# A change to a kernel

A Trainium2 kernel in raw Bass. Each change is traced through the code before it is run; then its result is given, and at the end why.

## The inputs

From the reference program:

~~~python
D_MODEL = 1024
BATCH = 1
SEQ = 256
DEPTH = 1
HEAD_DIM = 64
N_HEADS_NA = 8
N_HEADS_DIL = 8
D_NA = N_HEADS_NA * HEAD_DIM
D_DIL = N_HEADS_DIL * HEAD_DIM
D_MIX = D_NA + D_DIL
GRID_W = 64
NA_ROWS_MAX = 8
NA_COLS = 16
DIL_CONFIGS = ((128, 1), (512, 4), (2048, 16))
Q_BLOCK = 128
PEER_HEADS = 8
PEER_NKEYS = 128
PEER_N = PEER_NKEYS * PEER_NKEYS
PEER_DKEY = 256
PEER_TOPK = 16
PEER_TOKEN_BLOCK = 128
EPS = 1e-6
DEPTH_2 = 2
D_MIX_2 = D_MODEL
GLA_HEADS = 4
GLA_DK = 64
GLA_DV = 128
GLA_WIDTH = GLA_HEADS * GLA_DV
GLA_KEY_WIDTH = GLA_HEADS * GLA_DK
GLA_GATE_RANK = 16
GLA_GATE_TEMP = 16.0
GLA_CHUNK = 64
MLA_HEADS = 4
MLA_NOPE = 128
MLA_ROPE = 64
MLA_QK = MLA_NOPE + MLA_ROPE
MLA_DV = 128
MLA_WIDTH = MLA_HEADS * MLA_DV
MLA_Q_RANK = 256
MLA_KV_RANK = 128
ROPE_THETA = 10000.0
IN_SPLITS = (GLA_KEY_WIDTH, GLA_KEY_WIDTH, GLA_WIDTH, GLA_GATE_RANK, GLA_WIDTH,
             MLA_Q_RANK, MLA_KV_RANK, MLA_ROPE, MLA_WIDTH)
D_IN = sum(IN_SPLITS)
def setup_inputs(seed=0):
    out = dict(first_inputs(seed))
    for name, value in second_inputs(seed + 1).items():
        if name != "x":
            out[name + "_2"] = value
    return out
def setup_inputs(seed=0):
    import zlib
    import numpy as np
    out = dict(_drawn_inputs(seed))
    spreads = {}
    factors = {'norm1_g': 2.939,
     'out_norm_na_g': 3.858,
     'out_norm_dil_g': 3.702,
     'b_gla_gate_2': 8.0,
     'gla_norm_g_2': 4.926,
     'mla_q_norm_g_2': 8.0,
     'mla_kv_norm_g_2': 8.0,
     'q_head_g_2': 8.0,
     'k_head_g_2': 8.0}
    for name, (base, spread) in spreads.items():
        noise = np.random.default_rng([zlib.crc32(name.encode()), seed]).standard_normal(out[name].shape)
        drawn = base * np.exp(spread * noise) if base else spread * noise
        out[name] = __import__('jax').numpy.asarray(drawn.astype(out[name].dtype))
    for name, factor in factors.items():
        out[name] = (out[name] * factor).astype(out[name].dtype)
    return out
~~~

## The kernel

This version passes the check below. Parts that the changes do not touch are left out, as marked.

~~~python
from contextlib import ExitStack
import numpy as np
import concourse.bass as bass
from concourse import mybir
ALU = mybir.AluOpType
ACT = mybir.ActivationFunctionType
F32 = mybir.dt.float32
BF16 = mybir.dt.bfloat16
U32 = mybir.dt.uint32
I32 = mybir.dt.int32
AX = mybir.AxisListType
P = 128
S = 256
NT = S // P
D = 1024
KD = D // P
EPS = 1e-6
NEG = 1e30
HD = 64
NH = 16
GRID_W = 64
ROWS = S // GRID_W
RPB_R, RPB_C = 15, 31
PH = 8
NKEY = 128
TOPK = 16
SLOTS = PH * TOPK
GROUP = 8
NG = NT * SLOTS // GROUP
PIECES = NT * PH // 2
GPP = NG // PIECES
LAYERS = 2
GH, GDK, GDV, GCH = 4, 64, 128, 64
GATE_TEMP = 16.0
MH, NOPE, ROPE, MDV = 4, 128, 64, 128
QK = NOPE + ROPE
QR, KVR = 256, 128
D_IN = 2512
LR = 16
O_V, O_LR, O_GG, O_C, O_MG = 512, 1024, 1040, 1552, 2000
CW = QR + KVR + ROPE
CONST = {}
# ... lines 43 to 47 left out
NCONST = _at
def shape_constants():
    c = np.zeros((P, NCONST), np.float32)
    def put(name, value):
        a, b = CONST[name]
        c[:, a:b] = value
# ... lines 54 to 67 left out
    d = np.abs(q - k)
    count = (d <= 64).astype(int) + (d % 4 == 0) + (d % 16 == 0)
    logc = np.log(np.maximum(count, 1).astype(np.float64))
    slopes = 2.0 ** (-(np.arange(8) + 1.0))
# ... lines 72 to 74 left out
class Banks:
    def __init__(self):
        self.uses = [0] * 8
        self.jobs = {}
        self.next = 0
        self.base = None
    def plan(self, name, bank=None):
        if bank is None:
            bank, self.next = self.next, (self.next + 1) % 6
        self.jobs[name] = (bank, self.uses[bank], self.base is not None)
        self.uses[bank] += 1
    def start_layer(self):
        self.base = list(self.uses)
    def end_layer(self):
        self.per_layer = [u - b for u, b in zip(self.uses, self.base)]
    def before(self, name, layer):
        bank, n, in_layer = self.jobs[name]
        return bank, (layer * self.per_layer[bank] + n if in_layer else n)
ADA = [2, 3, 0, 1] + list(range(4, 12))
# ... lines 94 to 125 left out
def router_schedule():
    return [("pq", 0), ("sc", 0, 0), ("pq", 1), ("pq", 2), ("pq", 3)] + [
        ("sc", t, ch) for ch in range(4) for t in range(NT) if (t, ch) != (0, 0)]
def y_schedule():
    out = [("ada", 10), ("oT", 1)]
    for t in range(NT):
        out += [("half", ch, t, 1) for ch in range(2)]
    return out
def mla_schedule():
    out = []
    for h in range(MH + 2):
        if h < MH:
            out.append(("ms", h))
        if 1 <= h <= MH:
            out.append(("mPT", h - 1))
        if h >= 2:
            out.append(("mPV", h - 2))
        if h == MH:
            out.append(("cT2", 0))
    return out
def plan_banks():
# ... lines 147 to 172 left out
        elif kind in ("nab", "ada", "S", "PT"):
# ... lines 174 to 180 left out
    for job in router_schedule():
        if job[0] == "pq":
            if job[1] == 0:
                for t in range(NT):
# ... lines 185 to 251 left out
class Chain:
    def __init__(self, eng, sem):
        self.eng, self.sem, self.n, self.turn = eng, sem, 0, None
    def step(self, ins):
        ins.then_inc(self.sem, 1)
        self.n += 1
    def wait(self):
        self.eng.wait_ge(self.sem, self.n if self.turn is None else self.turn * self.per + self.n)
    def link(self, ins):
        self.step(ins)
        self.wait()
    def loop(self, turn, per):
        self.turn, self.per, self.from_ = turn, per, self.n
    def end_loop(self, turns):
        assert self.n - self.from_ == self.per, (self.n - self.from_, self.per)
        self.n, self.turn = self.from_ + self.per * turns, None
def program(nc, x, c, ada_w, ada_b, norm1_g, w_in, na_rpb, out_norm_na_g, out_norm_dil_g, w_out, norm2_g,
            peer_wq, peer_subkeys, peer_u, peer_v, final_g, positions_2, norm_g_2, w_in_2, w_gla_gate_up_2,
            b_gla_gate_2, gla_norm_g_2, mla_q_norm_g_2, w_uq_2, mla_kv_norm_g_2, w_ukv_2, q_head_g_2,
            k_head_g_2, w_out_2, shape_const, dil_bias_const, out):
    ctx = ExitStack()
    with ctx:
        def sb(name, shape, dt=F32):
            return ctx.enter_context(nc.sbuf_tensor(name, shape, dt))
        def sem(name):
            return ctx.enter_context(nc.semaphore(name))
        banks = plan_banks()
        bank = [ctx.enter_context(nc.psum_tensor(f"bank{i}", [P, 512], F32)) for i in range(8)]
        wring = sb("wring", [P, 4, 4096])
        xrow = sb("xrow", [P, NT, D])
        hrow = sb("hrow", [P, NT, D])
        hT = sb("hT", [P, KD, S])
        modb = sb("modb", [P, 6, D])
        gains = sb("gains", [P, 3, D])
        R = sb("R", [P, 16384])
        vec_rows = sb("vec_rows", [24, P])
        vec = sb("vec", [P, 24])
        gain1 = sb("gain1", [P, KD])
        shift1 = sb("shift1", [P, KD])
        start = sb("start", [P, 640])
        pT = sb("pT", [P, 2, 512])
        const = sb("const", [P, NCONST - 640])
        skrow = sb("skrow", [P, 2, P])
        skT = sb("skT", [P, 2, P])
        ids = sb("ids", [P, NT * SLOTS], U32)
        gates = sb("gates", [P, NT * SLOTS])
        rope = sb("rope", [P, NT, 2, ROPE // 2])
        small = sb("small", [P, 256])
        def region(at, *shape, dt=F32):
            n = int(np.prod(shape))
            v = R[:, at:at + n] if dt == F32 else R[:, at:at + n].bitcast(dt)
            names = "abcd"[:len(shape)]
            return v if len(shape) == 1 else v.rearrange(
                f"p ({' '.join(names)}) -> p {' '.join(names)}", **dict(zip(names[1:], shape[1:])))
        kept = ["ident", "segment", "same_chunk", "causal", "inv_freq", "iota"]
        at_const, where = 0, {}
        for name in kept:
            a, b = CONST[name]
            where[name] = const[:, at_const:at_const + b - a]
            at_const += b - a
        ident, segment, causal, inv_freq, iota = (where[n] for n in ("ident", "segment", "causal", "inv_freq", "iota"))
        same_chunk = where["same_chunk"].bitcast(U32)
        first_sums = region(0, 4, 2, 512)
        ada_sum = [modb[:, 0, 0:512], modb[:, 0, 512:1024], modb[:, 1, 512:1024]]
        junk1 = modb[:, 1, 0:512].bitcast(BF16)
        bias = region(0, NH, NT, S)
        qkT = region(8192, 16, S)
        vrow = region(12288, NT, D)
        flip = start[:, 0:P]
        na_window = start[:, P:640].rearrange("p (t s) -> p t s", t=NT)
        na_raw = [hrow[:, :, :].rearrange("p a b -> p (a b)").rearrange("p (h s) -> p h s", h=8), region(14336, 8, S)]
# ... lines 323 to 325 left out
        pqT = region(0, 16, S)
        scores = region(4096, PIECES, 4, NKEY)
        one_piece = region(8192, 4, NKEY)
        cand = region(8704, 2, TOPK * TOPK)
        hit = region(9216, 4, TOPK, TOPK)
        top_v = region(10240, 2, 2, TOPK)
        top_i = region(10304, 2, 2, TOPK, dt=U32)
        best_v = region(10368, 2, TOPK)
        best_j = region(10400, 2, TOPK, dt=U32)
        best_ab = region(10432, 2, 2, TOPK, dt=U32)
        picked = region(10496, 2, 2, TOPK)
        shifted = region(10560, 2, TOPK)
        ytmp = region(14336, 2, 512)
        urow = wring[:, 0:2, :].rearrange("p a (b d) -> p (a b) d", d=D)
        vgat = wring[:, 2:4, :].rearrange("p a (b d) -> p (a b) d", d=D)
        diag = hT[:, :, :].rearrange("p a b -> p (a b)").rearrange("p (s m) -> p s m", m=P)
        zeros = pT[:, 0, 0:P]
        ones = gates[:, 0:P]
        M = modb[:, :, :].rearrange("p a b -> p (a b)")
        def mod_region(at, *shape):
            n = int(np.prod(shape))
            names = "abcd"[:len(shape)]
            return M[:, at:at + n].rearrange(
                f"p ({' '.join(names)}) -> p {' '.join(names)}", **dict(zip(names[1:], shape[1:])))
# ... lines 350 to 370 left out
        knT = region(9088, MH, S)
        qrT = region(10112, 2, S)
        krT = region(10624, 2, S)
        mT = region(11136, 2, 384)
        mE = region(11904, 2, 384)
        mPT = pT[:, :, 0:384]
        silu_g = region(12672, NT, 512)
        silu_m = region(13696, NT, 512)
        wide = region(14720, 768)
        kpe = region(15488, NT, ROPE)
        kpr = region(15616, NT, ROPE)
        gains2 = gains[:, 1:3, :].rearrange("p a b -> p (a b)")
        g_in, g_gla, g_q, g_kv = gains2[:, 0:1024], gains2[:, 1024:1152], gains2[:, 1152:1408], gains2[:, 1408:1536]
        g_qh, g_kh = gains2[:, 1536:1728], gains2[:, 1728:1920]
        def col(a, n=1):
            return small[:, a:a + n]
        cT, csil = col(0, 8), col(8, 8)
        ss, rstd = col(16, 16), col(32, 16)
        accmin = col(48, 4)
        rsum = small[:, 56:88].rearrange("p (t h) -> p t h", t=NT)
        rinv = small[:, 88:104].rearrange("p (t h) -> p t h", t=NT)
        bgate = col(104, 2)
        posf = col(106, 2)
        posi = small[:, 108:110].bitcast(I32)
        a8 = small[:, 112:128].rearrange("p (b s) -> p b s", b=2)
        g8 = small[:, 128:144].rearrange("p (b s) -> p b s", b=2)
        w8 = small[:, 144:160].rearrange("p (b s) -> p b s", b=2)
        idu = small[:, 160:176].bitcast(U32).rearrange("p (b s) -> p b s", b=2)
        idv = small[:, 176:192].bitcast(U32).rearrange("p (b s) -> p b s", b=2)
        decay = small[:, 192:200].rearrange("p (a c) -> p a c", a=2)
        ssh, rstdh = col(200, 24), col(224, 24)
        eps = col(248)
        minus_half = col(249)
        gsum = small[:, 208:224]
        ssg = col(240, 8)
        w_landed = [sem(f"w_landed{i}") for i in range(4)]
        bank_full = [sem(f"bank_full{i}") for i in range(8)]
        bank_free = [sem(f"bank_free{i}") for i in range(8)]
        x_landed, c_landed, const_landed, gains_landed = sem("x_landed"), sem("c_landed"), sem("const_landed"), sem("gains_landed")
        ident_landed, vec_landed = sem("ident_landed"), sem("vec_landed")
        first_half_landed = [sem(f"first_half_landed{i}") for i in range(4)]
        hT_modulated = sem("hT_modulated")
        squares_ready = sem("squares_ready")
        inv_rms_ready = sem("inv_rms_ready")
        heads_ready = sem("heads_ready")
        adab_landed, rpb_landed, dil_landed, sk_landed = sem("adab_landed"), sem("rpb_landed"), sem("dil_landed"), sem("sk_landed")
        fing_landed, gains2_landed = sem("fing_landed"), sem("gains2_landed")
        act_step, dve_step, pool_step = sem("act_step"), sem("dve_step"), sem("pool_step")
        consts_set = sem("consts_set")
        silu_ready = sem("silu_ready")
        ada_summed = sem("ada_summed")
        ang_ready = sem("ang_ready")
        rope_ready = sem("rope_ready")
        rstd_ready = sem("rstd_ready")
        rows_ready = sem("rows_ready")
        masked_ready = sem("masked_ready")
# ... lines 427 to 430 left out
        gate_exp = sem("gate_exp")
        ids_ready = sem("ids_ready")
        u_landed = [sem(f"u_landed{i}") for i in range(GROUP)]
        v_landed = [sem(f"v_landed{i}") for i in range(GROUP)]
        u_free = sem("u_free")
        gelu_ready = sem("gelu_ready")
# ... lines 437 to 447 left out
        def claim(pe, job, l=None):
            b, n = banks.before(job, l)
            if l is not None or n > 0:
                pe.wait_ge(bank_free[b], n)
            return bank[b]
        def full(ins, job):
            ins.then_inc(bank_full[banks.jobs[job][0]], 1)
        def await_full(eng, job, l=None):
            b, n = banks.before(job, l)
            eng.wait_ge(bank_full[b], n + 1)
            return bank[b]
        def free(ins, job):
            ins.then_inc(bank_free[banks.jobs[job][0]], 1)
        def drained(eng, job, l=None):
            b, n = banks.before(job, l)
            eng.wait_ge(bank_free[b], n + 1)
        def wait_alone(eng):
            eng.sem_inc(waits_passed, 1)
        def quad(ap):
            return ap.rearrange("p (a b) -> p a b", a=4)
        def chunk_dram(w, l, a, b):
            return w[l, :, a:b].rearrange("(k p) n -> p k n", p=P)
        W1 = []
        for job in ([("ada", i) for i in range(4)]
                    + [("qk", 0, 1), ("qk", 1, 1), ("ada", 4), ("v", 2, 1), ("qk", 3, 1), ("ada", 5), ("ada", 6),
                       ("qk", 4, 1), ("ada", 7), ("v", 5, 1), ("ada", 8), ("ada", 9), ("y", 0, 1), ("y", 1, 1),
                       ("pq", 0, 1), ("ada", 10), ("ada", 11), ("pq", 1, 1), ("pq", 2, 1), ("pq", 3, 1)]):
            w = {"ada": ada_w, "qk": w_in, "v": w_in, "y": w_out, "pq": peer_wq}[job[0]]
            W1.append((w, 512 * (ADA[job[1]] if job[0] == "ada" else job[1]), job))
        W1_AT = {job: n for n, (_, _, job) in enumerate(W1)}
        CPL = 8
        W1_USES = len(W1) // 4
        def slot512(n):
            return wring[:, n % 4, :].rearrange("p (k m) -> p k m", k=KD)
        def weights1(pe, job):
            n = W1_AT[job]
            pe.wait_ge(w_landed[n % 4], 16 * (n // 4 + 1))
            return slot512(n)
        DMAS2 = [1, 2, 1, 2, 1, 1, 1, 1]
        def landed2(eng, n, l):
            s = n % 4
            per = 16 * (DMAS2[s] + DMAS2[s + 4])
            here = 16 * sum(DMAS2[j] for j in range(s, n + 1, 4))
            eng.wait_ge(w_landed[s], l * per + 16 * W1_USES + here)
            return wring[:, s, :]
# ... lines 493 to 495 left out
        def _(sp):
# ... lines 497 to 508 left out
            def layer_chunk(n, l):
                dst, s = wring[:, n % 4, :], w_landed[n % 4]
                if n == 3:
                    sp.dma_start(dst[:, 0:1536].rearrange("p (k m) -> p k m", k=2),
                                 w_uq_2[l].rearrange("(k p) n -> p k n", p=P)).then_inc(s, 16)
                    sp.dma_start(dst[:, 1536:2560], w_ukv_2[l]).then_inc(s, 16)
                elif n == 1:
                    d = dst.rearrange("p (k m) -> p k m", k=KD)
                    sp.dma_start(d[:, :, 0:LR], chunk_dram(w_in_2, l, O_LR, O_LR + LR)).then_inc(s, 16)
                    sp.dma_start(d[:, :, LR:LR + CW], chunk_dram(w_in_2, l, O_C, O_C + CW)).then_inc(s, 16)
                else:
                    w, a = {0: (w_in_2, 0), 2: (w_in_2, O_V), 4: (w_in_2, O_GG), 5: (w_in_2, O_MG),
                            6: (w_out_2, 0), 7: (w_out_2, 512)}[n]
                    sp.dma_start(dst.rearrange("p (k m) -> p k m", k=KD), chunk_dram(w, l, a, a + 512)).then_inc(s, 16)
            sp.wait_ge(u_free, NG * GROUP)
            sp.wait_ge(v_free, NG * GROUP - 6)
            for n in range(4):
                if n == 2:
                    sp.wait_ge(v_free, NG * GROUP)
                layer_chunk(n, 0)
            with sp.Fori(0, LAYERS - 1) as l:
                for n in range(4, CPL):
                    await_full(sp, LAST2[n - 4], l)
# ... lines 532 to 542 left out
        def _(pool):
# ... lines 544 to 549 left out
            for t in range(NT):
                for g in range(2):
                    drained(pool, ("xT", t, g))
            for r in range(ROWS):
                pb, qt = 64 * (r % 2), r // 2
                for kr in range(ROWS):
                    src = bass.AP(na_rpb.tensor, (kr - r + 7) * RPB_C - 48, [[1, 64], [RPB_R * RPB_C, 8], [1, 64]])
                    pool.dma_start(na_raw[qt][pb:pb + 64, :, kr * GRID_W:(kr + 1) * GRID_W], src).then_inc(rpb_landed, 16)
            for i in range(2):
                await_full(pool, ("adac", i))
            pool.dma_start(gains[:, 0, :], final_g.partition_broadcast(P)).then_inc(fing_landed, 16)
            pool.dma_start(bias[:, 8:16, :, :].rearrange("p h t s -> p (h t s)"), dil_bias_const).then_inc(dil_landed, 16)
            pool.dma_start(gains[:, 2, 0:512], out_norm_na_g[0].partition_broadcast(P)).then_inc(gains_landed, 16)
            pool.dma_start(gains[:, 2, 512:1024], out_norm_dil_g[0].partition_broadcast(P)).then_inc(gains_landed, 16)
            pool.dma_start(gains[:, 1, :], norm2_g[0].partition_broadcast(P)).then_inc(gains_landed, 16)
            pool.dma_start(skrow[:, :, :], peer_subkeys[0].rearrange("s n d -> n s d")).then_inc(sk_landed, 16)
            def load_gains(l):
                at = 0
                for g, n in ((norm_g_2, 1024), (gla_norm_g_2, 128), (mla_q_norm_g_2, 256), (mla_kv_norm_g_2, 128),
                             (q_head_g_2, QK), (k_head_g_2, QK)):
                    pool.dma_start(gains2[:, at:at + n], g[l].partition_broadcast(P)).then_inc(gains2_landed, 16)
                    at += n
                pool.dma_start(bgate, b_gla_gate_2[l].rearrange("(a p) -> p a", p=P), allow_slow_non_contiguous=True).then_inc(gains2_landed, 16)
                pool.dma_start(up[0:LR, :, :], w_gla_gate_up_2[l].rearrange("k (a m) -> k a m", a=2)).then_inc(gains2_landed, 16)
            def gather(dst, table, index, landed):
                wait_alone(pool)
                pool.indirect_dma_start(dst, None, table, bass.IndirectOffsetOnAxis(index, 0)).then_inc(landed, 16)
            def stage_ids(dst, n):
                wait_alone(pool)
                chain.link(pool.tensor_copy(dst, ids[:, bass.ds(n * GROUP, GROUP)] if not isinstance(n, int)
                                            else ids[:, n * GROUP:(n + 1) * GROUP]))
            def u_rows(n, s, b, first=False):
                if not first:
                    pool.wait_ge(u_free, (n - 1) * GROUP + s + 1)
                gather(urow[:, s, :], peer_u[0], idu[:, b, s:s + 1], u_landed[s])
            def v_rows(n, s, b, first=False):
                if not first:
                    pool.wait_ge(v_free, (n - 1) * GROUP + s + 1)
                gather(vgat[:, s, :], peer_v[0], idv[:, b, s:s + 1], v_landed[s])
            def piece(n, k, first=False, last=False):
                for b in range(GPP):
                    more = not (last and b == GPP - 1)
                    if more:
                        if b == GPP - 1:
                            pool.wait_ge(ids_ready, k + 2)
                        stage_ids(idu[:, (b + 1) % 2, :], n + b + 1)
                    stage_ids(idv[:, b % 2, :], n + b)
                    for s in range(GROUP):
                        if more:
                            u_rows(n + b + 1, s, (b + 1) % 2)
                        if first and b == 0 and s % (GROUP // 2) == 0:
                            await_full(pool, ("pq", 2 + s // (GROUP // 2), 1))
                        v_rows(n + b, s, b % 2, first and b == 0)
            def inverse_rms(n, *norms):
                pool.wait_ge(squares_ready, n)
                wait_alone(pool)
                for sums, _, dim in norms:
                    chain.step(pool.tensor_scalar(sums, sums, 1.0 / dim, EPS, ALU.mult, ALU.add))
                chain.wait()
                wait_alone(pool)
                for sums, dst, _ in norms:
                    chain.step(pool.tensor_tensor(dst, sums, minus_half.to_broadcast([P, sums.shape[-1]]), ALU.pow))
                chain.wait()
                pool.sem_inc(inv_rms_ready, 1)
            for g in range(2):
                inverse_rms(g + 1, (ss[:, 2 * g:2 * g + 2], rstd[:, 2 * g:2 * g + 2], 512))
            for t in range(NT):
                inverse_rms(3 + t, (ss[:, t:t + 1], rstd[:, t:t + 1], D))
            pool.wait_ge(rows_ready, 4 * NT)
            load_gains(0)
            pool.wait_ge(ids_ready, 1)
            stage_ids(idu[:, 0, :], 0)
            for s in range(GROUP):
                if s == 0:
                    pool.wait_ge(ada_summed, 12)
                if s == GROUP // 2:
                    await_full(pool, ("pq", 1, 1))
                u_rows(0, s, 0, first=True)
            piece(0, 0, first=True)
            with pool.Fori(1, PIECES - 1) as k:
                chain.loop(k - 1, 2 * GPP)
                piece(k * GPP, k)
                chain.end_loop(PIECES - 2)
            piece(NG - GPP, PIECES - 1, last=True)
            inverse_rms(5, (ss[:, 1:2], rstd[:, 1:2], D))
            def layer(l, last=False):
                inverse_rms(l * 5 + 6, (ss[:, 5:6], rstd[:, 5:6], D))
                inverse_rms(l * 5 + 7, (ss[:, 6:8], rstd[:, 6:8], QR), (ss[:, 8:10], rstd[:, 8:10], KVR))
                inverse_rms(l * 5 + 8, (ssh[:, 0:16], rstdh[:, 0:16], QK))
                inverse_rms(l * 5 + 9, (ssg, ssg, GDV))
                if not last:
                    pool.wait_ge(gains2_used, l + 1)
                    load_gains(l + 1)
                    inverse_rms(l * 5 + 10, (ss[:, 4:5], rstd[:, 4:5], D))
            for l in range(LAYERS):
                layer(l, l == LAYERS - 1)
        @block.scalar
        def _(act):
            chain = Chain(act, act_step)
            act.dma_start(cT, c[0].rearrange("(k p) -> p k", p=P), allow_slow_non_contiguous=True).then_inc(c_landed, 16)
            a, b = CONST["ident"]
            act.dma_start(ident, shape_const[:, a:b]).then_inc(ident_landed, 16)
            act.dma_start(xrow[:, :, :], x[0].rearrange("(t p) d -> p t d", p=P)).then_inc(x_landed, 16)
            act.dma_start(vec_rows[0:16, :], ada_b[0, 0:2 * D].rearrange("(k p) -> k p", p=P)).then_inc(vec_landed, 16)
            act.dma_start(vec_rows[16:24, :], norm1_g[0].rearrange("(k p) -> k p", p=P)).then_inc(vec_landed, 16)
            for name in kept[1:]:
                a, b = CONST[name]
                act.dma_start(where[name], shape_const[:, a:b]).then_inc(const_landed, 16)
            a, b = CONST["flip"]
            act.dma_start(flip, shape_const[:, a:b]).then_inc(const_landed, 16)
            a, b = CONST["na_window"]
            act.dma_start(na_window.rearrange("p t s -> p (t s)"), shape_const[:, a:b]).then_inc(const_landed, 16)
            act.dma_start(posi, positions_2[0].rearrange("(t p) -> p t", p=P), allow_slow_non_contiguous=True).then_inc(const_landed, 16)
            def squares(srcs, cols, junk=junk1):
                for src, i in zip(srcs, cols):
                    w = int(np.prod(src.shape[1:]))
                    chain.link(act.activation(junk[:, 0:w], src, ACT.Square, accum_out=ss[:, i:i + 1]))
                act.sem_inc(squares_ready, 1)
            def rms(srcs, dim, cols, junk=junk1):
                for src, i in zip(srcs, cols):
                    w = int(np.prod(src.shape[1:]))
                    chain.link(act.activation(junk[:, 0:w], src, ACT.Square, accum_out=ss[:, i:i + 1]))
                a, b = cols[0], cols[-1] + 1
                chain.link(act.activation(ss[:, a:b], ss[:, a:b], ACT.Ln, scale=1.0 / dim, bias=eps))
                act.activation(rstd[:, a:b], ss[:, a:b], ACT.Exp, scale=-0.5).then_inc(rstd_ready, 1)
# ... lines 675 to 679 left out
            def evac_T(kind, l=None, tiles=range(NT), groups=range(2)):
                for t in tiles:
                    for g in groups:
                        pb = await_full(act, (kind, t, g), l)
                        free(act.activation(hT[:, 4 * g:4 * g + 4, t * P:(t + 1) * P], quad(pb[:, :]), ACT.Copy), (kind, t, g))
            def ada_out(i):
                n = ADA[i]
                pb = await_full(act, ("ada", i))
                free(act.activation(modb[:, n // 2, (n % 2) * 512:(n % 2 + 1) * 512], pb[:, :], ACT.Copy), ("ada", i))
# ... lines 689 to 692 left out
            def evac_qk(n, j):
                pb = await_full(act, ("qk", n, j))
                i = {0: 0, 1: 4, 3: 8, 4: 12}[n] + 2 * j
                free(act.activation(qkT[:, i:i + 2, :].rearrange("p a b -> p (a b)"), pb[:, :], ACT.Copy,
                                    scale=-HD ** -0.5 if n in (0, 3) else 1.0), ("qk", n, j))
            def evac_v(n, t):
                pb = await_full(act, ("v", n, t))
                a = 0 if n == 2 else 512
                free(act.activation(vrow[:, t, a:a + 512], pb[:, :], ACT.Copy), ("v", n, t))
            def norm_heads(g):
                act.wait_ge(heads_ready, g + 1)
                squares([hrow[:, t, g * 512:(g + 1) * 512] for t in range(NT)], [2 * g, 2 * g + 1])
            def evac_oT(g):
                for t in range(NT):
                    pb = await_full(act, ("oT", t, g))
                    free(act.activation(hT[:, 4 * g:4 * g + 4, t * P:(t + 1) * P], quad(pb[:, :]), ACT.Copy), ("oT", t, g))
            for job in front_schedule():
# ... lines 710 to 713 left out
                elif kind == "v":
                    for t in range(NT):
                        evac_v(h, t)
                elif kind == "block" and job[2] % 2 == 1:
                    evac_qk(h, job[2] // 2)
                elif kind == "v tile":
# ... lines 720 to 742 left out
            def exponentials_of_gates(k):
                act.wait_ge(softmax_shift, k + 1)
                wait_alone(act)
                act.activation(shifted, shifted, ACT.Exp).then_inc(gate_exp, 1)
            def peer_group(n, b, first=False):
                act.wait_ge(u_free, (n + 1) * GROUP)
                act.activation(g8[:, b, :], a8[:, b, :], ACT.Gelu).then_inc(gelu_ready, 1)
                act.wait_ge(weights_ready, n + 1)
                for s in range(GROUP):
                    if not first:
                        act.wait_ge(v_free, (n - 2) * GROUP + s + 1)
                    act.activation(diag[:, b * GROUP + s, :], ident, ACT.Copy, scale=w8[:, b, s:s + 1]).then_inc(diag_ready, 1)
            for job in router_schedule():
                if job[0] == "pq":
                    ch = job[1]
                    for j in range(2):
                        pb = await_full(act, ("pq", ch, j))
                        i = 4 * ch + 2 * j
                        free(act.activation(pqT[:, i:i + 2, :].rearrange("p a b -> p (a b)"), pb[:, :], ACT.Copy), ("pq", ch, j))
                        if (ch, j) == (3, 1):
                            peer_group(0, 0, first=True)
                    if ch == 1:
                        exponentials_of_gates(0)
                else:
                    _, t, g = job
                    pb = await_full(act, job)
                    free(act.activation(scores[:, 4 * t + g, :, :].rearrange("p a b -> p (a b)"), pb[:, :], ACT.Copy), job)
            def piece(k, first=False, last=False):
                for b in range(GPP):
                    if not (first and b == 0):
                        peer_group(k * GPP + b, b % 2, first and b < 2)
                    if b == (2 if first else 1) and not last:
                        exponentials_of_gates(k + 1)
            def norm_after(t):
                act.wait_ge(x_ready, NT + 2 * t + 1)
                if t == 0:
                    rms([xrow[:, t, :]], D, [t])
                else:
                    squares([xrow[:, t, :]], [t])
            piece(0, first=True)
            with act.Fori(1, PIECES // NT) as k:
                piece(k)
            piece(PIECES // NT)
            norm_after(0)
            act.wait_ge(x_ready, NT + 2)
            rms([xrow[:, 0, :]], D, [4])
            with act.Fori(PIECES // NT + 1, PIECES - 1) as k:
                piece(k)
            piece(PIECES - 1, last=True)
            evac_T("zT", 0, [0])
            norm_after(1)
            def layer(l, last=False):
                act.wait_ge(x_ready, l * NT + NT * 3)
                squares([xrow[:, 1, :]], [5], junk)
                evac_T("zT", l, [1])
                for t in range(NT):
# ... lines 799 to 802 left out
                    if t == 0:
                        for j in range(2):
                            pb = await_full(act, ("gqk", j), l)
                            dst = (gqT, gkT)[j]
                            free(act.activation(dst.rearrange("p a b -> p (a b)"), pb[:, :], ACT.Copy,
                                                scale=GDK ** -0.5 if j == 0 else 1.0), ("gqk", j))
                pb = await_full(act, ("lr",), l)
# ... lines 810 to 816 left out
                def values(t):
                    pb = await_full(act, ("gv", t), l)
                    free(act.activation(gv[:, t, :], pb[:, :], ACT.Copy), ("gv", t))
# ... lines 820 to 828 left out
                def decays():
                    act.wait_ge(dve_to_act, l * 2 + 1)
                    act.activation(eb.rearrange("p a b -> p (a b)"), bcum.rearrange("p a b -> p (a b)"), ACT.Exp,
                                   scale=1.0 / GATE_TEMP).then_inc(exp_gate, 1)
                    act.activation(ki.rearrange("p a b -> p (a b)"), bcum.rearrange("p a b -> p (a b)"), ACT.Exp,
                                   scale=-1.0 / GATE_TEMP).then_inc(exp_gate, 1)
                    act.wait_ge(dve_to_act, l * 2 + 2)
                    act.activation(ke.rearrange("p a b -> p (a b)"), ke.rearrange("p a b -> p (a b)"), ACT.Exp,
                                   scale=1.0 / GATE_TEMP).then_inc(exp_gate, 1)
# ... lines 838 to 864 left out
                values(1)
                for kind, dst in (("gg", silu_g), ("mg", silu_m)):
                    for t in range(NT):
                        pb = await_full(act, (kind, t), l)
                        free(act.activation(dst[:, t, :], pb[:, :], ACT.Silu), (kind, t))
                        if kind == "mg" and t == 0:
                            for odd in range(2):
                                pb = await_full(act, ("go", odd), l)
# ... lines 873 to 878 left out
                for t in range(NT):
                    for kind, dst in (("qnT", qnT), ("knT", knT)):
                        pb = await_full(act, (kind, t), l)
                        free(act.activation(dst[:, :, t * P:(t + 1) * P], quad(pb[:, :]), ACT.Copy), (kind, t))
                for kind, dst in (("qrT",  qrT), ("krT", krT)):
                    pb = await_full(act, (kind,), l)
                    free(act.activation(dst.rearrange("p a b -> p (a b)"), pb[:, :], ACT.Copy), (kind,))
# ... lines 886 to 907 left out
        def _(pe):
            def transpose_tile(kind, t, rows_before, l=None):
                pe.wait_ge(rows_ready, rows_before + t + 1)
                for g in range(2):
                    pb = claim(pe, (kind, t, g), l)
                    for j in range(4):
                        a = (4 * g + j) * P
                        last = pe.transpose(pb[:, j * P:(j + 1) * P], hrow[:, t, a:a + P], ident)
                    full(last, (kind, t, g))
            def tile_products(kind, jobs, w, t, l=None):
                for g in range(2):
                    drained(pe, (kind, t, g), l)
                for j, job in enumerate(jobs):
                    pb = claim(pe, job, l) if t == 0 else bank[banks.jobs[job][0]]
                    for i in range(2):
                        a, o = (2 * j + i) * P, i * S + t * P
                        for k in range(KD):
                            last = pe.matmul(pb[:, o:o + P], w[:, k, a:a + P], hT[:, k, t * P:(t + 1) * P],
                                             start=k == 0, stop=k == KD - 1)
                    if t == NT - 1:
                        full(last, job)
            def rows_product(job, w, n, t, l=None, k0=0, wcol=0):
                pb = claim(pe, job, l)
                for k in range(KD):
                    last = pe.matmul(pb[:, 0:n], hT[:, k, t * P:(t + 1) * P], w[:, k, wcol:wcol + n], start=k == 0, stop=k == KD - 1)
                full(last, job)
            def columns_block(job, w, j, i, modulated=False):
                pb = claim(pe, job) if i == 0 else bank[banks.jobs[job][0]]
                a = (2 * j + i) * P
                for k in range(KD):
                    if modulated and i == 0:
                        pe.wait_ge(hT_modulated, k + 1)
                    last = pe.matmul(pb[:, i * S:(i + 1) * S], w[:, k, a:a + P], hT[:, k, :], start=k == 0, stop=k == KD - 1)
                if i == 1:
                    full(last, job)
            def columns_product(job, w, j, modulated=False):
                for i in range(2):
                    columns_block(job, w, j, i, modulated)
            def ada(i):
                pe.wait_ge(ada_summed, i + 1)
                pb = claim(pe, ("ada", i))
                full(pe.matmul(pb[:, :], ones, ada_sum[i % 3], start=True, stop=True), ("ada", i))
# ... lines 950 to 965 left out
            def neighbourhood_rows(n):
                pe.wait_ge(rpb_landed, 16 * ROWS * ROWS)
                pb = claim(pe, ("nab", n))
                qt, part = n // 4, n % 4
                full(pe.matmul(pb[:, :], flip, na_raw[qt][:, 2 * part:2 * part + 2, :].rearrange("p a b -> p (a b)"),
                               start=True, stop=True), ("nab", n))
            def output_half(ch, t, half):
                if ch == 0:
                    drained(pe, ("oT", t, half))
                y = ("y", ch, t)
                w = weights1(pe, ("y", ch, 1))
                pb = claim(pe, y) if half == 0 else bank[banks.jobs[y][0]]
                for k in range(4 * half, 4 * half + 4):
                    last = pe.matmul(pb[:, :], hT[:, k, t * P:(t + 1) * P], w[:, k, :], start=k == 0, stop=k == KD - 1)
                if half == 1:
                    full(last, y)
            def scores_of(h):
                if h % 8 == 0:
                    for ch in ((0, 1) if h == 0 else (3, 4)):
                        for j in range(2):
                            drained(pe, ("qk", ch, j))
                qi, ki_ = (h // 2, 4 + h // 2) if h < 8 else (8 + (h - 8) // 2, 12 + (h - 8) // 2)
                p0 = HD * (h % 2)
                pb = claim(pe, ("S", h))
                for qt in range(NT):
                    last = pe.matmul(pb[:, qt * S:(qt + 1) * S], qkT[p0:p0 + HD, qi, qt * P:(qt + 1) * P],
                                     qkT[p0:p0 + HD, ki_, :], start=True, stop=True)
                full(last, ("S", h))
            def transpose_probs(h):
                pe.wait_ge(exp_ready, 2 * h + 2)
                pb = claim(pe, ("PT", h))
                for qt in range(NT):
                    for kt in range(NT):
                        a = (2 * qt + kt) * P
                        last = pe.transpose(pb[:, a:a + P], Em[:, h % 2, qt, kt * P:(kt + 1) * P], ident)
                full(last, ("PT", h))
# ... lines 1002 to 1017 left out
            def transpose_heads(g):
                for t in range(NT):
                    pe.wait_ge(rows_ready, NT * (g + 1) + t + 1)
                    pb = claim(pe, ("oT", t, g))
                    for j in range(4):
                        a = (4 * g + j) * P
                        last = pe.transpose(pb[:, j * P:(j + 1) * P], hrow[:, t, a:a + P], ident)
                    full(last, ("oT", t, g))
# ... lines 1026 to 1061 left out
            def transpose_subkeys():
                pe.wait_ge(sk_landed, 16)
                pb = claim(pe, ("skT",))
                for s in range(2):
                    last = pe.transpose(pb[:, s * P:(s + 1) * P], skrow[:, s, :], ident)
                full(last, ("skT",))
# ... lines 1068 to 1093 left out
            def peer_group(n, b, t):
                pb = [bank[banks.jobs[("peer", t, half)][0]] for half in range(2)]
                for s in range(GROUP):
                    pe.wait_ge(v_landed[s], 16 * (n + 1) if isinstance(n, int) else n * 16 + 16)
                    pe.wait_ge(diag_ready, n * GROUP + s + 1)
                    for half in range(2):
                        last = pe.matmul(pb[half][:, :], diag[:, b * GROUP + s, :], vgat[:, s, half * 512:(half + 1) * 512],
                                         start=False, stop=False, skip_group_check=True)
                    last.then_inc(v_free, 1)
            pe.wait_ge(ids_ready, 1)
            for t in range(NT):
                for half in range(2):
# ... lines 1106 to 1218 left out
                def transpose_context(t, g):
                    pb = claim(pe, ("cT2", t, g), l)
                    for j in range(4):
                        a = (4 * g + j) * P
                        last = pe.transpose(pb[:, j * P:(j + 1) * P], hrow[:, t, a:a + P], ident)
                    full(last, ("cT2", t, g))
# ... lines 1225 to 1272 left out
        def _(dve):
            chain = Chain(dve, dve_step)
            def bc(ap, *shape):
                return ap.to_broadcast([P, *shape])
# ... lines 1277 to 1296 left out
            def fold_gain(s, g):
                chain.link(dve.scalar_tensor_tensor(modb[:, s, :], modb[:, s, :], 1.0, gains[:, g, :], ALU.add, ALU.mult))
# ... lines 1299 to 1357 left out
            PI = float(np.nextafter(np.float32(np.pi), np.float32(0)))
            dve.tensor_scalar(rf, rf, PI, -PI, ALU.min, ALU.max).then_inc(ang_ready, 1)
            def neighbourhood_bias(i):
                qt, part = i // 4, i % 4
                pb = await_full(dve, ("nab", i))
                free(dve.tensor_tensor(bias[:, 2 * part:2 * part + 2, qt, :], bc(na_window[:, qt, :].unsqueeze(1), 2, S),
                                       pb[:, :].rearrange("p (a b) -> p a b", a=2), ALU.subtract), ("nab", i))
            def normalize(g):
                dve.wait_ge(exp_ready, 2 * (8 * g + 8))
                chain.link(dve.reciprocal(rinv, rsum[:, :, 8 * g:8 * g + 8]))
                for qt in range(NT):
                    pb = await_full(dve, ("O", g, qt))
                    free(dve.tensor_tensor(hrow[:, qt, g * 512:(g + 1) * 512].rearrange("p (h d) -> p h d", h=8),
                                           pb[:, :].rearrange("p (h d) -> p h d", h=8),
                                           bc(rinv[:, qt, :].unsqueeze(2), 8, HD), ALU.mult), ("O", g, qt))
                for qt in range(NT):
                    drained(dve, ("O", g, qt))
                dve.sem_inc(heads_ready, 1)
            def scale_heads(g):
                dve.wait_ge(inv_rms_ready, 1 + g)
                for t in range(NT):
                    a, i = slice(g * 512, (g + 1) * 512), 2 * g + t
                    dve.scalar_tensor_tensor(hrow[:, t, a], hrow[:, t, a], rstd[:, i:i + 1], gains[:, 2, a],
                                             ALU.mult, ALU.mult).then_inc(rows_ready, 1)
# ... lines 1382 to 1422 left out
            def add_gated(job, gate, ch, t, i, ready=None):
                pb = await_full(dve, job)
                a = slice(ch * 512, (ch + 1) * 512)
                free(dve.tensor_tensor(ytmp[:, i, :], pb[:, :], modb[:, gate, a], ALU.mult), job)
                drained(dve, job)
                ins = dve.tensor_tensor(xrow[:, t, a], xrow[:, t, a], ytmp[:, i, :], ALU.add)
                if ready is None:
                    chain.link(ins)
                else:
                    ins.then_inc(ready, 1)
# ... lines 1433 to 1435 left out
            def modulated(t):
                dve.wait_ge(x_ready, t + 1)
                dve.wait_ge(inv_rms_ready, 3 + t)
                chain.link(dve.scalar_tensor_tensor(hrow[:, t, :], xrow[:, t, :], rstd[:, t:t + 1], modb[:, 4, :], ALU.mult, ALU.mult))
                dve.tensor_tensor(hrow[:, t, :], hrow[:, t, :], modb[:, 3, :], ALU.add).then_inc(rows_ready, 1)
# ... lines 1441 to 1447 left out
            def steps_done():
                chain.wait()
                if chain.turn is not None:
                    wait_alone(dve)
# ... lines 1452 to 1467 left out
            def best_halves(k):
                chain.wait()
                chain.link(dve.tensor_copy(one_piece.rearrange("p a b -> p (a b)"),
                                           scores[:, bass.ds(k, 1), :, :].rearrange("p o a b -> p (o a b)")))
                top16([(one_piece[:, j, :], top_v[:, j // 2, j % 2, :], top_i[:, j // 2, j % 2, :]) for j in range(4)])
            def best_pairs(k):
                chain.wait()
                chain.link(dve.tensor_tensor(cand.rearrange("p h (a b) -> p h a b", a=TOPK),
                                             bc(top_v[:, :, 0, :].unsqueeze(3), 2, TOPK, TOPK),
                                             bc(top_v[:, :, 1, :].unsqueeze(2), 2, TOPK, TOPK), ALU.add))
                top16([(cand[:, h, :], best_v[:, h, :], best_j[:, h, :]) for h in range(2)])
                chain.wait()
                chain.step(dve.tensor_tensor(shifted, best_v, bc(best_v[:, :, 0:1], 2, TOPK), ALU.subtract))
                chain.wait()
                dve.sem_inc(softmax_shift, 1)
                chain.step(dve.tensor_scalar(best_ab[:, :, 0, :], best_j, 4, None, ALU.logical_shift_right))
                chain.step(dve.tensor_scalar(best_ab[:, :, 1, :], best_j, 15, None, ALU.bitwise_and))
# ... lines 1485 to 1508 left out
            def peer_group(n, b, t):
                for s in range(GROUP):
                    dve.wait_ge(u_landed[s], n * 16 + 16)
                    dve.tensor_tensor_reduce(urow[:, s, :], urow[:, s, :], hrow[:, t, :], 1.0, 0.0, ALU.mult, ALU.add,
                                             a8[:, b, s:s + 1]).then_inc(u_free, 1)
                dve.wait_ge(gelu_ready, n + 1)
                dve.tensor_tensor(w8[:, b, :], g8[:, b, :], gates[:, bass.ds(n * GROUP, GROUP)], ALU.mult).then_inc(weights_ready, 1)
            dve.wait_ge(rows_ready, 4 * NT)
            def piece(k, t, next_piece, first=False):
                steps = {0: [best_halves], 1: [best_pairs], 2: [experts_and_gates]}
                if first:
                    steps = {1: [best_halves], 2: [best_pairs, experts_and_gates]}
                for b in range(GPP):
                    peer_group(k * GPP + b, b % 2, t)
                    for step in steps.get(b, []) if next_piece else []:
                        for job in router_schedule():
                            if job[0] == "sc" and step is best_halves:
                                drained(dve, job)
                        step(k + 1)
                if next_piece:
                    chain.wait()
            def after_peer(t):
                for part in range(2):
                    add_gated(("peer", t, part), 5, part, t, part, x_ready if part == 1 else None)
                dve.wait_ge(fing_landed, 16)
                dve.wait_ge(x_ready, NT + 2 * t + 1)
                if t == 0:
                    dve.wait_ge(rstd_ready, 2)
                else:
                    dve.wait_ge(inv_rms_ready, 5)
                dve.scalar_tensor_tensor(xrow[:, t, :], xrow[:, t, :], rstd[:, t:t + 1], gains[:, 0, :],
                                         ALU.mult, ALU.mult).then_inc(x_ready, 1)
            def layer_norm(l, t, rms_count, x_count):
                dve.wait_ge(gains2_landed, l * 128 + 128)
                if rms_count is None:
                    dve.wait_ge(rstd_ready, 3)
                else:
                    dve.wait_ge(inv_rms_ready, rms_count)
                dve.wait_ge(x_ready, x_count)
                dve.scalar_tensor_tensor(hrow[:, t, :], xrow[:, t, :], rstd[:, 4 + t:5 + t], g_in, ALU.mult, ALU.mult)\
                    .then_inc(rows_ready, 1)
# ... lines 1550 to 1564 left out
            def layer(l, last=False):
# ... lines 1566 to 1608 left out
                HR = ROPE // 2
# ... lines 1610 to 1730 left out
_INS = ["x", "c", "ada_w", "ada_b", "norm1_g", "w_in", "na_rpb", "out_norm_na_g", "out_norm_dil_g", "w_out", "norm2_g",
# ... lines 1732 to 1734 left out
def kernel(**inputs):
# ... lines 1736 to 1739 left out
    for name in _INS:
        a = np.ascontiguousarray(inputs[name])
        arrays[f"in_{name}"] = a
        args.append(nc.dram_tensor(f"in_{name}", a.shape, mybir.dt.from_np(a.dtype), kind="ExternalInput").ap())
    for name, a in zip(("shape_const", "dil_bias_const"), shape_constants()):
        arrays[name] = a
        args.append(nc.dram_tensor(name, a.shape, mybir.dt.from_np(a.dtype), kind="ExternalInput").ap())
    args.append(nc.dram_tensor("out_0", (1, S, D), F32, kind="ExternalOutput").ap())
# ... lines 1748 to 1751 left out
~~~

## The check

Each version is built for the chip and then run in the instruction-level simulator with its race detector on. The run must end, and the outputs must be finite and agree with the reference within bounds. A version can fail by a data race, a semaphore race, a deadlock, NaN or inf, wrong values, a read of memory that it has not written, or a refusal by the build. The simulator fills memory that was never written with NaN and refuses most reads of bytes that still belong to an earlier tile.

## Change 1, to the kernel above

~~~diff
--- before.py
+++ after.py
@@ -292,6 +292,8 @@
         pT = sb("pT", [P, 2, 512])
         const = sb("const", [P, NCONST - 640])
         skrow = sb("skrow", [P, 2, P])
+        idu = sb("idu", [P, 2 * TOPK], U32)
+        idv = sb("idv", [P, 2 * TOPK], U32)
         skT = sb("skT", [P, 2, P])
         ids = sb("ids", [P, NT * SLOTS], U32)
         gates = sb("gates", [P, NT * SLOTS])
@@ -395,8 +397,6 @@
         a8 = small[:, 112:128].rearrange("p (b s) -> p b s", b=2)
         g8 = small[:, 128:144].rearrange("p (b s) -> p b s", b=2)
         w8 = small[:, 144:160].rearrange("p (b s) -> p b s", b=2)
-        idu = small[:, 160:176].bitcast(U32).rearrange("p (b s) -> p b s", b=2)
-        idv = small[:, 176:192].bitcast(U32).rearrange("p (b s) -> p b s", b=2)
         decay = small[:, 192:200].rearrange("p (a c) -> p a c", a=2)
         ssh, rstdh = col(200, 24), col(224, 24)
         eps = col(248)
@@ -576,30 +576,33 @@
                 pool.indirect_dma_start(dst, None, table, bass.IndirectOffsetOnAxis(index, 0)).then_inc(landed, 16)
             def stage_ids(dst, n):
                 wait_alone(pool)
-                chain.link(pool.tensor_copy(dst, ids[:, bass.ds(n * GROUP, GROUP)] if not isinstance(n, int)
-                                            else ids[:, n * GROUP:(n + 1) * GROUP]))
+                chain.link(pool.tensor_copy(dst, ids[:, bass.ds(n * GROUP, GPP * GROUP)] if not isinstance(n, int)
+                                            else ids[:, n * GROUP:(n + GPP) * GROUP]))
             def u_rows(n, s, b, first=False):
                 if not first:
                     pool.wait_ge(u_free, (n - 1) * GROUP + s + 1)
-                gather(urow[:, s, :], peer_u[0], idu[:, b, s:s + 1], u_landed[s])
+                i = b * GROUP + s
+                gather(urow[:, s, :], peer_u[0], idu[:, i:i + 1], u_landed[s])
             def v_rows(n, s, b, first=False):
                 if not first:
                     pool.wait_ge(v_free, (n - 1) * GROUP + s + 1)
-                gather(vgat[:, s, :], peer_v[0], idv[:, b, s:s + 1], v_landed[s])
+                i = b * GROUP + s
+                gather(vgat[:, s, :], peer_v[0], idv[:, i:i + 1], v_landed[s])
             def piece(n, k, first=False, last=False):
                 for b in range(GPP):
                     more = not (last and b == GPP - 1)
                     if more:
                         if b == GPP - 1:
                             pool.wait_ge(ids_ready, k + 2)
-                        stage_ids(idu[:, (b + 1) % 2, :], n + b + 1)
-                    stage_ids(idv[:, b % 2, :], n + b)
+                            stage_ids(idu[:, :], n + GPP)
+                    if b == 0:
+                        stage_ids(idv[:, :], n)
                     for s in range(GROUP):
                         if more:
-                            u_rows(n + b + 1, s, (b + 1) % 2)
+                            u_rows(n + b + 1, s, (b + 1) % GPP)
                         if first and b == 0 and s % (GROUP // 2) == 0:
                             await_full(pool, ("pq", 2 + s // (GROUP // 2), 1))
-                        v_rows(n + b, s, b % 2, first and b == 0)
+                        v_rows(n + b, s, b, first and b == 0)
             def inverse_rms(n, *norms):
                 pool.wait_ge(squares_ready, n)
                 wait_alone(pool)
@@ -618,7 +621,7 @@
             pool.wait_ge(rows_ready, 4 * NT)
             load_gains(0)
             pool.wait_ge(ids_ready, 1)
-            stage_ids(idu[:, 0, :], 0)
+            stage_ids(idu[:, :], 0)
             for s in range(GROUP):
                 if s == 0:
                     pool.wait_ge(ada_summed, 12)
@@ -627,7 +630,7 @@
                 u_rows(0, s, 0, first=True)
             piece(0, 0, first=True)
             with pool.Fori(1, PIECES - 1) as k:
-                chain.loop(k - 1, 2 * GPP)
+                chain.loop(k - 1, 2)
                 piece(k * GPP, k)
                 chain.end_loop(PIECES - 2)
             piece(NG - GPP, PIECES - 1, last=True)
~~~

### Trace

1. The diff, hunk by hunk.
- Hunk 1 adds the SBUF tensors `idu` and `idv`, each `[P, 2 * TOPK]` U32.
- Hunk 2 removes the old `idu`/`idv` views of `small[:, 160:192]`.
- Hunk 3 makes `stage_ids` copy `GPP * GROUP` columns of `ids`. `u_rows` and `v_rows` index column `b * GROUP + s`. `piece` stages `idu` only at `b == GPP - 1` and `idv` only at `b == 0`, both whole. It touches `pool_step`, `ids_ready`, `u_free`, `v_free`, `u_landed`, `v_landed`.
- Hunk 4 makes the first staging write all of `idu`.
- Hunk 5 changes the chain steps per loop turn from `2 * GPP` to 2.

2. Numbers. `NT` = 2, `SLOTS` = 128, `GROUP` = 8, `NG` = 256/8 = 32, `PIECES` = 8, `GPP` = 4. A piece holds 32 ids, and `2 * TOPK` = 32, so source and destination of each copy are 32 U32 columns wide. The largest index column is 3·8 + 7 = 31. The dtype and the Pool `tensor_copy` SBUF to SBUF are legal, with no PSUM operand.

3. Space, in bytes per partition, since the total is near the limit. wring 65536, xrow 8192, hrow 8192, hT 8192, modb 24576, gains 12288, R 65536, vec_rows 512, vec 96, gain1 32, shift1 32, start 2560, pT 4096, skrow 1024, skT 1024, ids 1024, gates 1024, rope 512, small 1024. The sum is 205472. `const` depends on `NCONST`, whose lines are left out. The Trainium skill, page "SBUF — State Buffer", gives about 208 KiB usable, which leaves about 7,400 for `const` and the new 256 bytes. A refusal needs `const` above about 7,100 bytes, that is about 1,780 columns for six small constants. The total cannot be formed exactly; the growth is small.

4. Bounds of the `ids` reads. `idu` is staged at `n + GPP` only when `more` holds. For the last loop turn k = 6, n = 24, so columns 224..255 are read. In the last piece (n = 28), `more` is false at b = 3 and no `idu` staging happens. `idv` at n = 28 reads 224..255. All stay inside 256 columns.

5. Are the columns written before they are read? The first staging reads `ids[:, 0:32]` after `pool.wait_ge(ids_ready, 1)`. The staging at b = 3 of piece k reads piece k+1 after `pool.wait_ge(ids_ready, k + 2)`. In the old code that one wait was the only `ids_ready` wait before groups 4k+4..4k+7 were staged, so count k+2 has to cover all 32 columns of piece k+1. `idv` at b = 0 of piece k reads piece k, behind the wait for k+1 earlier in the same Pool stream. The writer, `experts_and_gates`, is left out.

6. Chain count. Piece 0: one link for `idv` at b = 0, one for `idu` at b = 3. A loop turn has the same 2, so `per` = 2 satisfies the assert in `end_loop`. With `from_` = F, turn k−1 waits for (k−1)·2 + F + 1 and then + 2, which are the real counts of `pool_step`. After the loop `n` = F + 12. The last piece adds one link. No wait is unreachable.

7. Index values. Piece 0: group 0 uses `idu` columns 0..7. At b = 0, 1, 2, `u_rows` for groups 1, 2, 3 use `(b + 1) % GPP` = 1, 2, 3, columns 8..31. At b = 3 `idu` is restaged with piece 1 and group 4 uses columns 0..7. `v_rows` for group n+b uses columns 8b..8b+7 of `idv`, staged with piece k. The ids match. Each `chain.link` waits for the copy before any gather reads it.

8. Write-after-read on `idu`. The gather is an asynchronous DMA: `pool.indirect_dma_start(..., bass.IndirectOffsetOnAxis(index, 0)).then_inc(landed, 16)`. Its read of the index column is known to be over only through `landed`. The Trainium skill, page "DMA: Bandwidth & Descriptors", names the completion semaphore as the only ordering an author has over a DMA. Pool never waits on `u_landed` directly; it learns of it through `u_free`, which DVE raises after `dve.wait_ge(u_landed[s], n * 16 + 16)`.

9. What did the old code have? At b, it overwrote slot (b+1)%2, last read by the gathers of group n+b−1. In the previous b, `u_rows(n + b, s)` waited `u_free >= (n+b−1)·8 + s + 1`, at s = 7 the value (n+b)·8, which means all of group n+b−1 was consumed. That closed the overwrite by two-slot rotation.

10. Does the new code keep that? Piece 0, b = 2 issues the u gathers of group 3, reading `idu` columns 24..31. Their waits are `u_free >= 16 + s + 1`, at most 24, which covers groups 0..2 only. At b = 3 `stage_ids(idu[:, :], 4)` writes columns 0..31, including 24..31. Group 3 is consumed at `u_free` = 25..32, a count Pool first waits for after the copy.

11. Does another wait before the copy close it? The `v_free` waits at b = 2 reach 16, that is v group 1, which implies weights and u of group 1, not u of group 3. `ids_ready >= 2` is raised by `experts_and_gates`, run on DVE in `piece` at step key 2, directly after `peer_group(k * GPP + 2)`. So DVE has then waited on `u_landed` for group 2, not group 3. `wait_alone` is only `sem_inc(waits_passed, 1)`. Nothing orders the copy after the eight gathers of group 3. For middle turn k = 3: group 15 reads columns 24..31, `u_free` is waited to 120, and 128 is needed; the same gap. It recurs up to k = 6.

12. `idv`. Piece 0, b = 3 issues v gathers of group 3 on columns 24..31, waiting `v_free` up to 24. Piece 1, b = 0 starts with `stage_ids(idv[:, :], 4)` with no wait before it. Group 3's v gathers are known landed only at `v_free` = 32. The last of them is the Pool instruction just ahead of the copy. This is a second unordered overwrite, met one group later.

13. Does Pool program order help, as descriptors are made on the Q7 cores? The Trainium skill, page "GPSIMD Engine Reference", warns that consecutive Pool instructions are not a barrier between Q7 cores: a core starts the next instruction when its own share is done. The copy on one core can therefore run while the index is still being read elsewhere. Program order does not close steps 11 and 12.

14. Weighing. Shapes, bounds, counts and values agree, and no deadlock appears. A space refusal is possible only for an unseen large `const`. The missing order between the group 3 u gathers reading `idu[:, 24:32]` and the whole-tensor restaging at b = 3 of piece 0 holds on every schedule and is met first; the `idv` overwrite follows. The run is expected to stop with a data race on `idu`.

Verdict before the run: it fails with a data race (chance of passing: 12 in 100).

### Result

The version failed with a data race.

~~~text
RaceCondition: Single-core race (core 0)
WRITE(idu) without proper synchronization with prior op READ(idu) that updates u_landed0 to 64, but this WRITE only waited on u_landed0 >= 48.
Prior Instruction I-421 :  PL DMACopy out=[dt.float32@wring_set:[[16384, 128], [1, 1024]]] in=[dt.float32@in_peer_u_set:[[1024, 16384], [1, 1024]], dt.uint32@idu_set+24:[[32, 128], [1, 1]], R[Pool_last_index_419]] queue=qPoolDynamic mode=Copy oob_is_err=True cce_op=AluOpType.bypass single_packet=False ant_dge_precooked=False  update:S[u_landed0]+=16
Current Instruction I-499 :  PL TensorCopy out=[dt.uint32@idu_set:[[32, 128], [1, 32]]] in=[dt.uint32@ids_set+32:[[256, 128], [1, 32]]]  update:S[pool_step]++1
~~~

## Trying a fix

Steps 10 and 11 found it: I-499 rewrites `idu` having waited only for `u_landed0 >= 48`, while group 3's gather I-421, reading column 24, raises it to 64. Step 12's `idv` overwrite is the same slip. Each whole-tensor copy needs the last group's consumption count.

~~~diff
--- before.py
+++ after.py
@@ -595,6 +595,9 @@
                         if b == GPP - 1:
                             pool.wait_ge(ids_ready, k + 2)
+                            pool.wait_ge(u_free, (n + GPP) * GROUP)
                             stage_ids(idu[:, :], n + GPP)
                     if b == 0:
+                        if not first:
+                            pool.wait_ge(v_free, n * GROUP)
                         stage_ids(idv[:, :], n)
                     for s in range(GROUP):
~~~

`u_free` at `(n + GPP) * GROUP` follows DVE's waits for every u gather of the piece; `v_free` at `n * GROUP` follows PE's waits for every earlier v gather. The main new risk is deadlock. DVE consumes u of group n+3 without v of that group, and PE consumes v of group n-1 without u of group n+1, so neither wait closes a cycle in the printed code. Chain counts are unchanged; left-out lines remain a small risk. Chance of passing: 88 in 100.

The patched version passed the check.

The patched version passed, so both copies with the added waits are accepted; it was not run on a chip. The patch cures the fault and keeps the whole-piece staging. Each restaging now waits for a whole group where gathers waited slot by slot. Neither of the two waits was tested alone. "Each whole-tensor copy needs" is too wide: the first copies into `idu` and `idv` overwrite no earlier index and need no such count, and for the later copies waits for the completion counts of all the gathers whose indices are overwritten would also serve.

## Why change 1 failed

A write over a gather's index must follow that gather's completion count. The message faults I-499 for lacking this order, and the page cited in step 8 likewise names that semaphore as the author's ordering. Before the change, rotation between two slots let the previous b's slot-by-slot waits protect the next overwrite.

The chip case is not run. The page cited in step 13 says consecutive Pool instructions are no barrier between Q7 cores; when a gather reads its index is not settled here, so harm is possible and unsettled.

The trace in hindsight. Steps 10 and 11 decided it. Two phrases are false. Step 11 puts `experts_and_gates` "directly after" `peer_group(k * GPP + 2)`; in the first piece `best_pairs` runs between them, and the conclusion stands. The other is in step 12: "the Pool instruction just ahead of the copy"; `wait_alone(pool)` issues a `sem_inc` between them, which does not order the copy after the gather. The `idv` race of step 12 follows from the code, but no run reported it: the check stopped earlier, and the patched version already carries its wait. The space doubt of step 3 is settled: the version was built. Steps 5 and 11 rested on the left-out `experts_and_gates` for where `ids_ready` is raised; the run's count agrees with step 11. Step 13 guessed when and where a gather reads its index.

To carry over. When a rotating pair of index slots for indirect DMAs becomes one buffer restaged whole, find every gather that reads an overwritten column and check that the waits ahead of the copy reach the completion count of each, directly or through its consumer's semaphore. Here each slot has its own semaphore.
